# A change to a kernel

A Trainium2 kernel in raw Bass. Each change is traced through the code before it is run; then its result is given, and at the end why.

## The inputs

From the reference program:

~~~python
D_MODEL = 1024
BATCH = 1
SEQ = 1024
DEPTH = 1
DEC_BATCH = 8
DEC_SEQ = 4
PAST_LEN = 8192
PAGE_SIZE = 128
H_A = 4
HD_A = 128
D_A = H_A * HD_A
CONV_W = 4
GDN_CHUNK = 64
H_B = 4
DH_B = 64
D_B = H_B * DH_B
SGU_CHUNK = 128
H_C = 4
N_C = 64
D_C = H_C * N_C
RANK_W = 64
RANK_A = 64
RANK_G = 128
D_MIX = D_A + D_B + D_C
AB_SPLITS = (D_A, D_A, D_A, D_A, H_A, H_A, D_B, D_B)
C_SPLITS = (D_C, D_C, D_C, RANK_W, RANK_A, RANK_G)
C_OFF = sum(AB_SPLITS)
N_C_IN = sum(C_SPLITS)
N_IN = C_OFF + N_C_IN
N_GROUPS = 4
EXPERTS_PER_GROUP = 4
N_EXPERTS = N_GROUPS * EXPERTS_PER_GROUP
TOP_K_IN_GROUP = 2
D_FF_E = 512
NORM_EPS = 1e-6
LN_EPS = 1e-5
GN_EPS = 64e-5
kernel_name = "hymba_style_gdn_sgu_rwkv7_hmoe_step"
~~~

The reference program's inputs, by name, type and shape:

~~~text
x_prompt: float32 [1, 1024, 1024]
x_sample: float32 [8, 4, 1024]
state_gdn: float32 [1, 8, 4, 128, 128]
state_gdn_conv: float32 [1, 8, 3, 1536]
state_rwkv: float32 [1, 8, 4, 64, 64]
state_rwkv_shift: float32 [1, 8, 1024]
norm_mix: float32 [1, 1024]
norm_ffn: float32 [1, 1024]
norm_final: float32 [1024]
w_in: float32 [1, 1024, 3592]
gdn_conv_w: float32 [1, 4, 1536]
gdn_a_log: float32 [1, 4]
gdn_dt_bias: float32 [1, 4]
gdn_norm_w: float32 [1, 128]
sgu_ln_w: float32 [1, 256]
sgu_ln_b: float32 [1, 256]
sgu_w: float32 [1, 4, 128, 128]
sgu_b: float32 [1, 4, 128]
rwkv_mu: float32 [1, 1024]
rwkv_w0: float32 [1, 256]
rwkv_w_up: float32 [1, 64, 256]
rwkv_a0: float32 [1, 256]
rwkv_a_up: float32 [1, 64, 256]
rwkv_g_up: float32 [1, 128, 256]
rwkv_k_k: float32 [1, 256]
rwkv_k_a: float32 [1, 256]
rwkv_r_k: float32 [1, 4, 64]
rwkv_ln_w: float32 [1, 256]
rwkv_ln_b: float32 [1, 256]
w_out: float32 [1, 1024, 1024]
router_group_w: float32 [1, 1024, 4]
router_group_b: float32 [1, 4]
router_expert_w: float32 [1, 1024, 16]
router_expert_b: float32 [1, 16]
expert_w_gate: float32 [1, 16, 1024, 512]
expert_w_up: float32 [1, 16, 1024, 512]
expert_w_down: float32 [1, 16, 512, 1024]
~~~

## The kernel

This version passes the check below. Parts that the changes do not touch are left out, as marked.

~~~python
from contextlib import ExitStack
import math
import numpy as np
import concourse.bass as bass
from concourse import mybir
ds = bass.ds
F32 = mybir.dt.float32
U32 = mybir.dt.uint32
I32 = mybir.dt.int32
ALU = mybir.AluOpType
ACT = mybir.ActivationFunctionType
AX_X = mybir.AxisListType.X
P = 128
D = 1024
KD = D // P
SEQ = 1024
NT = SEQ // P
NB, TB = 8, 4
NS = NB * TB
NTOK = SEQ + NS
NEXT = NTOK + NB
TILES = NT + 1
CH = 352
H = 4
HA = 128
HC = 64
CW = 4
DA, DB, DC = H * HA, H * HC, H * HC
NIN = 4 * DA + 2 * H + 2 * DB + 3 * DC + 64 + 64 + 128
COL_GATE = 4 * DA
COL_U = COL_GATE + 2 * H
COL_C = COL_U + 2 * DB
NORM_EPS, LN_EPS, GN_EPS, L2_EPS = 1e-6, 1e-5, 64e-5, 1e-6
LNEXP = "natural_log_exp_and_others"
SILU = "silu_and_others"
DECAY = -math.exp(-0.5)
ROWS = {}
_at = 0
for _n, _r in (("norm_mix", 8), ("norm_ffn", 8), ("gdn_conv_w", 48), ("rwkv_mu", 8), ("rwkv_w0", 2), ("rwkv_a0", 2),
               ("rwkv_k_k", 2), ("rwkv_k_a", 2), ("rwkv_r_k", 2), ("rwkv_ln_w", 2), ("rwkv_ln_b", 2),
               ("gdn_norm_w", 1)):
    ROWS[_n] = (_at, _r)
# ... lines 43 to 49 stand in the diff
MOE_SEMS = "g0 g1 g2 d0 d1 d2 r0 r1 r2 r3 st ix xg xTp xT gu silu he hT down acc y0 y1 y2 y3".split()
FIN_SEMS = "w x0 x1 x2 x3 x4 x5 x6 x7 x8 ones rstd y out".split()
GATE_PE = {"columns": 1, "transposes": 2, "sums": 3, "rows": 4}
GATE_ACT = {"columns": 1, "exps": 2, "decays": 3, "rows": 4}
GATE_DVE = {"inputs": 1, "ready": 2, "sums": 3, "decays": 4}
NEAR_OUT = {"rows_A": 16, "inverse_A": 32, "rows_C": 48, "inverse_C": 64}
ROWS_SLOT, SLOTS, RING = 32, 96, 4
RESIDUAL_AT, ROUTE_SIZE = 2496, 448
SPARE = ROWS_SLOT * RING
ROUNDS = (SLOTS + 1) // RING + 1
TABLE = ROUNDS * RING + RING
ROUND = 1.5 * 2.0 ** 23
NE, NG, EPG, FF = 16, 4, 4, 512
def tokens(t):
    return t * P
class Names(dict):
    __getattr__ = dict.__getitem__
class Ctx:
    def __init__(self, nc, stack):
        self.nc, self.stack = nc, stack
    def sb(self, name, *shape, dt=F32):
        return self.stack.enter_context(self.nc.sbuf_tensor(name, list(shape), dt))
def bc(ap, axis, n):
    u = ap.unsqueeze(axis)
    shape = list(u.shape)
# ... lines 75 to 83 left out
def make_ident(pool, m, s):
    pool.memset(m.ident[:], 0.0)
    pool.drain()
    pool.affine_select(out=m.ident[:], in_=m.ident[:], compare_op=ALU.not_equal, fill=1.0, base=0, pattern=[[-1, P]],
                       channel_multiplier=1).then_inc(s.consts, 1)
BLOCKS = [slice(32 * b, 32 * b + 32) for b in range(4)]
def make_masks(pool, m, s):
# ... lines 91 to 130 left out
    g.nop().then_inc(s.consts, 1)
def build(nc, A, O, debug=None):
    with ExitStack() as root:
        root.enter_context(nc.allow_non_contiguous_dma(reason="small transposed parameters and state rows"))
        def sems(prefix, names):
            return Names(**{n: root.enter_context(nc.semaphore(prefix + n)) for n in names})
        s = Names(**{n: nc.alloc_semaphore(name="s_" + n) for n in SEMS})
        ps = root.enter_context(nc.psum_tensor("ps", [P, 8, 512], F32))
        C = Ctx(nc, root)
        m = Names()
        m.ident, m.ones, m.causal, m.blk64 = (C.sb(n, P, P) for n in ("ident", "ones", "causal", "blk64"))
# ... lines 142 to 145 left out
        vecs = C.sb("vecs", P, NROWS)
        m.omka = C.sb("one_minus_ka", P, 2)
# ... lines 148 to 155 left out
        Q = Ctx(nc, persist)
        qkv = Q.sb("qkv", P, 12, NTOK)
        zg = Q.sb("zg", P, 4, NTOK)
        ub = Q.sb("ub", P, 2, NTOK)
        cb = Q.sb("cb", P, 8, NTOK)
        lw = Q.sb("lw", P, 2, NTOK)
        bb = Q.sb("bb", P, 2, NTOK)
        def vec(name, i=0, n=1):
            a = ROWS[name][0] + i
            return vecs[:, a:a + n]
        pre = [Q.sb(f"pre_{u}", P, 3 + SEQ + NB * (3 + TB)) for u in range(2)]
        kk = [pre[c][:, 0:NTOK] for c in range(2)]
# ... lines 168 to 172 left out
        LATE = 14592
        vbn = place("vbn", 0, P, 2, NTOK)
# ... lines 175 to 179 left out
        hT = place("hT", 4032, P, KD, NEXT)
        wbuf = [place(f"w_in_{u}", 12544 + 1024 * u, P, KD, P) for u in range(2)]
        wg = place("w_gate_cols", LATE, P, KD, 32)
        cst = place("conv_state_T", LATE + 256, P, 12, NB * 3)
# ... lines 184 to 189 left out
        ssq = place("mix_ssq", LATE + 2232, P, TILES, 2)
# ... lines 191 to 195 left out
        tmpA, tmpC = place("step_A", 3136, P, 240), place("step_C", 3520, P, 240)
        early_at = (1024, 1536, LATE, LATE + 1984)
        eac = [place(f"early_acum_{u}", o, P, 2, P) for u, o in enumerate(early_at)]
        eax = [place(f"early_aexc_{u}", o + 256, P, 2, P) for u, o in enumerate(early_at)]
        edm, endm = place("early_mid", LATE + 2752, P, 2, NT), place("early_minus_mid", LATE + 2768, P, 2, NT)
        norm_rows = nc.dram_tensor("norm_rows", [2, H, NTOK], F32, kind="Internal").ap()
        near = {x: nc.dram_tensor(f"near_rows_{x}", [P, NT * H, 32], F32, kind="Internal").ap() for x in "AC"}
        near_inv = {x: nc.dram_tensor(f"near_inverse_rows_{x}", [P, 32, 32], F32, kind="Internal").ap() for x in "AC"}
        gc_rows = nc.dram_tensor("log_decay_rows", [NT * H, P], F32, kind="Internal").ap()
        gc_sample = nc.dram_tensor("sample_log_decay_rows", [H, NS], F32, kind="Internal").ap()
        pairs = [("u0", "u1")] + [(f"q{j}", f"q{j + 1}") for j in range(0, 12, 2)]
        order = ["v0", "v1"] + ["c2", "c3", "tails", "c6", "c7", "c0"] \
            + [f"l{j}" for j in range(6)] + ["c1", "c4", "c5", "z0", "z1", "z2", "z3"]
        shift_order = [int(b[1:]) for b in order if b[0] == "c"]
        heads_of = [range(4, 8), range(4)]
        at = {b: n for n, b in enumerate(order)}
        weighted = ["v0", "v1"] + [b for pair in pairs for b in pair] + [b for b in order if b[0] in "cz"]
        base = {"v": COL_U + DB, "u": COL_U, "q": 0, "c": COL_C, "z": 3 * DA}
        rows = lambda i: P if i < NT else NS
        x_in = [s[f"x{i}"] for i in range(TILES)]
        w_in = (s.w0, s.w1)
        stage = qkv[:].rearrange("p a n -> p (a n)")
        rowtab = stage[0:NROWS, 0:P]
        cs_in = stage[0:NB * 3, 640:640 + 3 * DA]
# ... lines 220 to 226 stand in the diff
        shift = [zflat[:, 0:1 + SEQ], shift1[:]]
        spread = [[cb[:, 0], cb[:, 1], cb[:, 4], cb[:, 5]], [lw[:, 0], lw[:, 1], bb[:, 0], bb[:, 1]]]
        sq, rs, dtmp = acc[0], acc[1], zflat[:, 1 + SEQ:1 + SEQ + NTOK]
        kc_part = dtmp
        XB = 3 + SEQ
        cbf, vbf = cb[:].rearrange("p a n -> p (a n)"), vbn[:].rearrange("p a n -> p (a n)")
        vc = cbf[:, 0:TILES * DB].rearrange("p (t h d) -> p t h d", h=H, d=HC)
        sqv = cbf[:, TILES * DB:2 * TILES * DB].rearrange("p (t h d) -> p t h d", h=H, d=HC)
        tails_rows = vbf[0:3 + NB * 3, 0:3 * DA]
        free_at = 2 * TILES * DB
        sguw = cbf[:, free_at:free_at + H * P].rearrange("p (h n) -> p h n", h=H)
        last_rows = cbf[0:1 + NB, free_at + H * P:free_at + H * P + D]
        gt = cbf[:, free_at:free_at + 256 + NS]
        KH, TH, SUB = KD // 2, NTOK // 2, NTOK // 4
        A11, A12, A21, A22 = (hT[:, a:a + KH, t:t + TH] for t in (0, TH) for a in (0, KH))
        S1, S2, S3, S4 = (b.rearrange("p a n -> p (a n)").rearrange("p (k n) -> p k n", k=KH) for b in (lw[:], bb[:], zg[:, 0:2, :], cb[:, 6:8, :]))
        two_blocks = lambda a: [a[:, u * D:u * D + D].rearrange("p (k c) -> p k c", c=P) for u in range(2)]
        qf = qkv[:].rearrange("p a n -> p (a n)")
        w_pair = [two_blocks(qf[:, 2 * NTOK:4 * NTOK]), two_blocks(qf[:, 8 * NTOK:10 * NTOK]), [w[:] for w in wbuf], two_blocks(qf[:, 8 * NTOK:10 * NTOK]),
                  [w[:] for w in wbuf], two_blocks(cbf[:, 0:2 * NTOK]), two_blocks(cbf[:, 2 * NTOK:4 * NTOK])]
        four_sums = lambda a: [x[:, u * 512:u * 512 + 512].rearrange("p (k c) -> p k c", c=P) for x in a for u in range(2)]
        t_pair = [four_sums(pre), four_sums((qkv[:, 10, :], qkv[:, 11, :]))]
        dst_pair = [ub[:, 0:2, :]] + [qkv[:, j:j + 2, :] for j in range(0, 12, 2)]
        window = [pre[u][:, D:D + NB * (3 + TB)] for u in range(2)]
# ... lines 251 to 269 left out
        g = Names(qkv=qkv, zg=zg, ub=ub, cb=cb, lw=lw, bb=bb, kk=kk, vec=vec, g_all=g_all, beta_all=beta_all,
                            gcum=gcum, kdf=kdf, gl_all=gl_all, glS=glS)
        x_first = place("residual_first", RESIDUAL_AT + NT * D, P, D)
        early = sems("pre_", "zz z s w x0 out final".split())
        prompt_sems = Names(**{n: nc.alloc_semaphore(name="tp_" + n) for n in PROMPT_SEMS})
        prompt = prompt_stage(place, LATE, x_first, nc, A, O, prompt_sems, s, at["z3"] + 1, early, ps, m, g, gc_rows, near_inv)
        with nc.Block() as block:
            @block.sync
            def _(sp):
                def load_x(i):
                    src = A["x_prompt"][0, i * P:i * P + P, :] if i < NT else A["x_sample"].rearrange("b t d -> (b t) d")
                    sp.dma_start(x[i][0:rows(i), :], src).then_inc(x_in[i], 16)
# ... lines 282 to 291 left out
                for n, (r0, r) in ROWS.items():
# ... lines 293 to 299 left out
                    if n != "norm_mix":
                        sp.dma_start(rowtab[r0:r0 + r, :], src).then_inc(s.cs, 16)
                sp.dma_start(cs_in, A["state_gdn_conv"].rearrange("o b j c -> (o b j) c")).then_inc(s.cs, 16)
                sp.dma_start(hp_in, A["state_rwkv_shift"][0]).then_inc(s.cs, 16)
                sp.dma_start(sguw, A["sgu_w"][0].rearrange("h t s -> t h s")).then_inc(s.small, 16)
                for dst, src in (
# ... lines 306 to 312 left out
                    sp.dma_start(dst, src).then_inc(s.small, 16)
                sp.wait_ge(s.consts, CONSTS["wgz"])
                sp.dma_start(wg[:, :, 0:2 * H], A["w_in"][0, :, COL_GATE:COL_U].rearrange("(k p) c -> p k c", p=P)).then_inc(s.small, 16)
                def decays_in():
                    sp.wait_ge(s.gate_act, GATE_ACT["rows"])
                    sp.dma_start(gc_rows, gcr[:]).then_inc(s.gco, 16)
                    sp.dma_start(gc_sample, gcs[:]).then_inc(s.gco, 16)
                    sp.wait_ge(s.gco, 32)
                    for r in BLOCKS:
                        sp.dma_start(decA[r], gc_rows[:, r].partition_broadcast(32)).then_inc(s.decay_in, 16)
                def to_instances(x, n, rows, inv):
                    sp.wait_ge(s.near_rows, n)
                    sp.dma_start(near[x], rows[:]).then_inc(s.near_out, 16)
                    sp.wait_ge(s.near_out, NEAR_OUT["rows_" + x])
                    for r in BLOCKS:
                        sp.dma_start(inv[r], near[x][r].rearrange("j n i -> n j i")).then_inc(s.near_in, 16)
                def norms_by_head(n):
                    sp.wait_ge(s.rs, n + 1)
                    sp.dma_start(norm_rows[n], acc[n][0:P:32, :]).then_inc(s.rs_out, 16)
                    sp.wait_ge(s.rs_out, 16 * (n + 1))
                    sp.wait_ge(s.rs_in, 16 * H * n)
                    for i in range(H):
                        sp.dma_start(spread[n][i], norm_rows[n, i].partition_broadcast(P)).then_inc(s.rs_in, 16)
                def load_pair(p):
                    for u in range(2):
# ... lines 338 to 343 stand in the diff
                load_pair(2)
                for p in range(3, 5):
                    sp.wait_ge(s.prod, product(p - 2, 1, "M3"))
                    load_pair(p)
                sp.wait_ge(s.vout, 3)
                sp.wait_ge(s.rows_out, 16)
                load_pair(5)
                load_pair(6)
                for j in range(16, len(weighted)):
                    b = weighted[j]
                    if j < 18:
                        sp.wait_ge(s.prod, product(4, 1, "M3"))
                        sp.wait_ge(w_in[j % 2], 16 * (j // 2))
                    else:
                        sp.wait_ge(s.pj, at[weighted[j - 2]] + 1)
                    load_w(j)
                    if b == "c2":
                        decays_in()
                    if b == "c3":
                        norms_by_head(0)
                    if b == "c6":
                        norms_by_head(1)
                    if b == "c7":
                        to_instances("A", 1, LcA, invA)
                    if b == "z0":
# ... lines 369 to 379 left out
            def _(pool):
                make_ident(pool, m, s)
                pool.memset(wg[:], 0.0).then_inc(s.consts, 1)
                make_masks(pool, m, s)
                for b in range(NB):
                    for h in range(H):
                        pool.dma_start(m.sguS[TB * b:TB * b + TB, h, TB * b:TB * b + TB],
                                       A["sgu_w"][0, h, 0:TB, 0:TB].rearrange("t s -> s t")).then_inc(s.samp_w, 16)
# ... lines 388 to 402 left out
                pool.wait_ge(s.samp_w, 16 * NB * H)
                pool.tensor_tensor(m.sguS[:], m.sguS[:], bc(m.causal4[:], 1, H), ALU.mult).then_inc(s.consts, 1)
                weight_sums(2)
                pool.wait_ge(s.shc, 2)
                pool.dma_start(O["shift_prompt"].rearrange("o b d -> (o b) d"), last_rows[0:1, :]).then_inc(s.shift_out, 16)
                pool.dma_start(O["shift_sample"].rearrange("o b d -> (o b) d"), last_rows[1:1 + NB, :]).then_inc(s.shift_out, 16)
# ... lines 409 to 411 left out
                               vc[0:NS, NT].rearrange("p h d -> p (h d)")).then_inc(s.rows_out, 16)
                tiles = lambda a: a[:, 0:NT, :].rearrange("p t h -> p (t h)")
                for p in range(4, 7):
                    weight_sums(p)
                pool.wait_ge(s.decay_in, 16 * 4)
                pool.wait_ge(s.gate_dve, GATE_DVE["sums"])
                pool.tensor_tensor(decA[:], decA[:], bc(tiles(gcum), 2, 32), ALU.subtract)
                pool.drain()
                pool.tensor_scalar(decA[:], decA[:], 0.0, None, ALU.min).then_inc(s.decay, 1)
                pool.wait_ge(s.near_exp, 1)
                pool.tensor_tensor(decA[:], decA[:], bc(tiles(beta_all), 2, 32), ALU.mult)
                pool.drain()
                pool.tensor_tensor(decA[:], decA[:], bc(m.after32[:], 1, NT * H), ALU.mult).then_inc(s.decay, 1)
                pool.wait_ge(s.ev, at["tails"] + 1)
                pool.dma_start(O["gdn_conv_prompt"][0, 0], tails_rows[0:3, :]).then_inc(s.out_c, 16)
                pool.dma_start(O["gdn_conv_sample"].rearrange("o b j c -> (o b j) c"), tails_rows[3:27, :]).then_inc(s.out_c, 16)
                pool.wait_ge(s.shift_out, 32)
                pool.wait_ge(s.rows_out, 16)
                pool.wait_ge(s.out_c, 32)
                pool.wait_ge(s.near_in, 16 * 4)
                for j in range(1, 31):
                    near_step(pool, invA, tmpA, j)
                pool.nop().then_inc(s.invA, 1)
                prompt.pool_tiles(pool)
            @block.tensor
# ... lines 437 to 457 stand in the diff
                    begin(b)
                    for c in range(3):
                        if between:
                            between(c)
                        last = chunk(b, c)
                    last.then_inc(s.pj, 1)
                def seven_products(p, ch):
                    (wa, wb), (t1, t2, t3, t4) = w_pair[p], t_pair[p % 2]
                    b11, b21, b12, b22 = (w[:, a:a + KH, :] for w in (wa, wb) for a in (0, KH))
                    x = slice(ch * SUB, ch * SUB + SUB)
                    def multiply(name, w, a):
                        n = product(p, ch, name)
                        chunk_of, back = divmod(n - 7, 7)
                        if n <= 6:
                            pe.wait_ge(s.ev, 1 + (n - 1) // 3)
                        elif back == 0:
                            pe.wait_ge(s.copied, chunk_of + 1)
                        else:
                            pe.wait_ge(s.half_add, 6 * chunk_of + back)
                        for k in range(KH):
                            last = pe.matmul(of_product(p, ch, name), w[:, k, :], a[:, k, x], start=k == 0, stop=k == KH - 1)
                        last.then_inc(s.prod, 1)
                    if ch == 0:
                        for u in range(2):
                            pe.wait_ge(w_in[u], 16 * (p + 2))
# ... lines 483 to 502 left out
                def last_tokens(half):
                    for k in range(4):
                        last = pe.transpose(ps[0:1 + NB, 7, k * P:k * P + P], hT[:, 4 * half + k, SEQ - 1:NTOK:TB], m.ident[:])
                    last.then_inc(s.shT, 1)
                def values(i):
                    t0, k, n = batches[i]
                    for j in range(k):
                        for c in range(2):
                            last = pe.transpose(ps[0:n, 6 + j // 2, (j % 2) * DB + c * P:(j % 2) * DB + c * P + P],
                                                vbn[:, c, tokens(t0 + j):tokens(t0 + j) + n], m.ident[:])
                    last.then_inc(s.vT, 1)
                def mix(i):
                    t0, k, n = batches[i]
                    pe.wait_ge(s.vn, i + 1)
                    if i == 2:
                        pe.wait_ge(s.consts, CONSTS["sguS"])
                    if i >= 1:
                        pe.wait_ge(s.vout, i)
                    w = sguT if n == P else m.sguS
                    for j in range(k):
                        for h in range(H):
                            last = pe.matmul(ps[64 * (h % 2):64 * (h % 2) + 64, 6 + j // 2, (j % 2) * 256 + (h // 2) * P:(j % 2) * 256 + (h // 2) * P + n],
                                             vc[0:n, t0 + j, h, :], w[0:n, h, :], start=True, stop=True)
                    last.then_inc(s.mix, 1)
                pe.wait_ge(s.consts, CONSTS["ident"])
                for k in range(10):
                    pe.matmul(ps[:, 2, 0:P], m.ident[:], m.ident[:], start=True, stop=True)
# ... lines 530 to 544 stand in the diff
                for b in range(12):
                    pe.transpose(ps[:, 3, 24 * b:24 * b + 24], cs_in[:, b * P:b * P + P], m.ident[0:24, 0:24])
# ... lines 547 to 556 stand in the diff
                for h in range(H):
                    last = pe.transpose(ps[:, 6, h * P:h * P + P], sguw[:, h, :], m.ident[:])
                last.then_inc(s.sgT, 1)
                last_tokens(0)
                pe.wait_ge(s.hT, TILES + 2)
                seven_products(0, 0)
                pe.wait_ge(s.sgTd, 1)
                pe.wait_ge(s.shc, 1)
                values(0)
                seven_products(0, 1)
                pe.wait_ge(s.vc, 1)
                values(1)
                seven_products(1, 0)
                pe.wait_ge(s.vc, 2)
                values(2)
                seven_products(1, 1)
                last_tokens(1)
                g_p = g_all[:, 0:NT, :].rearrange("p t h -> p (t h)")
                def gate_columns():
                    pe.wait_ge(s.small, 16 * 11)
                    pe.wait_ge(s.vout, 3)
                    for k in range(KD):
                        for c in range(4):
                            pe.matmul(ps[NS * c:NS * c + NS, 6, 0:256], wg[:, k, :], hT[:, k, 256 * c:256 * c + 256], start=(k == 0), stop=(k == KD - 1))
                    for k in range(KD):
                        last = pe.matmul(ps[0:NS, 6, 256:256 + NS], wg[:, k, :], hT[:, k, SEQ:NTOK], start=(k == 0), stop=(k == KD - 1))
# ... lines 583 to 602 left out
                pe.wait_ge(s.shc, 2)
# ... lines 604 to 625 left out
                def part(n, *cs):
                    def parts():
                        if n == 0 and cs[0] == 0:
                            pe.wait_ge(s.gate_act, GATE_ACT["rows"])
                        if n == 3 and cs[0] == 0:
                            pe.wait_ge(s.near_read, 1)
                        for c in cs:
# ... lines 633 to 666 left out
                last.then_inc(s.pj, 1)
# ... lines 668 to 671 left out
                for j, (wt, lo, hi, blk, c0) in enumerate((
# ... lines 673 to 678 left out
                    last.then_inc(s.pj, 1)
# ... lines 680 to 682 left out
                def columns_z3(c):
# ... lines 684 to 688 left out
                    for k in range(KD):
                        last = pe.matmul(ps[:, (4, 5, 4)[c], 0:CH], wbuf[weighted.index("z3") % 2][:, k, :], hT[:, k, c * CH:c * CH + CH],
# ... lines 691 to 694 left out
            def _(act):
                act.dma_start(rowtab[0:KD, :], A["norm_mix"].rearrange("o (r p) -> (o r) p", p=P)).then_inc(s.rows, 16)
                act.preload_act_table_set(LNEXP)
                def stats(i):
                    n = rows(i)
                    act.wait_ge(x_in[i], 16)
                    act.activation(junk[0:n, :], x[i][0:n, :], ACT.Square, accum_out=ssq[0:n, i, 0:1])
                    act.drain()
                    act.activation(ssq[0:n, i, 1:2], ssq[0:n, i, 0:1], ACT.Ln, scale=1.0 / D, bias=NORM_EPS)
                    act.drain()
                    act.activation(ssq[0:n, i, 0:1], ssq[0:n, i, 1:2], ACT.Exp, scale=-0.5).then_inc(s.rstd, 1)
                def out(b, dst, f, bias=0.0):
                    act.wait_ge(s.pj, at[b] + 1)
# ... lines 708 to 726 left out
                def out_shift(j):
                    b, n = f"c{j}", shift_order.index(j)
                    buf, bufS = shift[n % 2], shiftS[n % 2][:]
                    act.wait_ge(s.pj, at[b] + 1)
# ... lines 731 to 737 left out
                def squares(n):
                    act.wait_ge(s.shift_out, 32)
# ... lines 740 to 744 left out
                def square(c):
                    act.wait_ge(s.kr, c + 1)
                    act.wait_ge(s.rs_out, 32)
                    act.activation(sq, kk[c], ACT.Square).then_inc(s.sq, 1)
                def norm_logs(n, *cs):
# ... lines 750 to 752 left out
                    for c in cs:
# ... lines 754 to 806 left out
                act.wait_ge(s.gate_pe, GATE_PE["rows"])
# ... lines 808 to 826 left out
                act.wait_ge(s.pj, at["tails"] + 1)
# ... lines 828 to 840 left out
                for j in range(2):
                    out(f"l{j}", lw[:, j, :], ACT.Sigmoid, vec("rwkv_w0", j))
                for j in range(2):
                    out(f"l{2 + j}", bb[:, j, :], ACT.Sigmoid, vec("rwkv_a0", j))
                act.wait_ge(s.pj, at["l5"] + 1)
                for j in range(2):
                    out(f"l{4 + j}", cb[:, 6 + j, :], ACT.Copy)
                act.preload_act_table_set(LNEXP)
                for e in range(4):
                    early_exps(e)
                out_shift(1)
                for e in range(4, NT):
                    early_exps(e)
                out_shift(4)
                out_shift(5)
                act.wait_ge(s.mixd, 8)
                act.wait_ge(s.kc, 2)
                out("z0", zg[:, 0, :], ACT.Silu)
                act.preload_act_table_set(LNEXP)
                prompt.act_first(act)
                out("z1", zg[:, 1, :], ACT.Silu)
                act.wait_ge(s.nrm_done, 10)
                out("z2", zg[:, 2, :], ACT.Silu)
                def out_z3(c):
                    act.wait_ge(s.zt, c + 1)
                    act.activation(zg[:, 3, c * CH:c * CH + CH], ps[:, (4, 5, 4)[c], 0:CH], ACT.Silu).then_inc(s.zte, 1)
                prompt.act_tiles(act, out_z3)
                prompt.act_last(act)
            @block.vector
            def _(dve):
# ... lines 871 to 903 stand in the diff
                dve.drain()
                dve.tensor_tensor(S2, S1, A11, ALU.subtract)
                dve.drain()
                dve.tensor_tensor(S4, A12, S2, ALU.subtract).then_inc(s.hT, 1)
                dve.wait_ge(s.consts, CONSTS["masks"])
                dve.wait_ge(s.sgT, 1)
                dve.tensor_tensor(sguT[:], ps[:, 6, :].rearrange("p (h t) -> p h t", h=H), bc(m.causal[:], 1, H), ALU.mult).then_inc(s.sgTd, 1)
                def last_tokens(half):
                    dve.wait_ge(s.shT, half + 1)
                    dve.tensor_copy(last_rows[:, half * 512:half * 512 + 512], ps[0:1 + NB, 7, :]).then_inc(s.shc, 1)
                def of_batch(i, a):
                    t0, k, n = batches[i]
                    return a[0:n, t0:t0 + k].rearrange("p t h d -> p (t h) d")
                def stat(i, a):
                    t0, k, n = batches[i]
                    return st4[0:n, a, t0:t0 + k, :].rearrange("p t h -> p (t h)")
                def centre(i):
                    t0, k, n = batches[i]
                    src = ps[0:n, 6:8, :].rearrange("p a (h d) -> p (a h) d", d=HC)[:, 0:k * H, :]
                    mu, var, c3, s3 = stat(i, 0), stat(i, 1), of_batch(i, vc), of_batch(i, sqv)
                    dve.wait_ge(s.vT, i + 1)
                    dve.tensor_reduce(mu, src, AX_X, ALU.add)
                    dve.drain()
                    dve.tensor_scalar(mu, mu, 1.0 / HC, None, ALU.mult)
                    dve.drain()
# ... lines 929 to 980 left out
                def conv(j):
                    x, u = qkv[:, j, :], j % 2
                    dve.drain()
                    by_seq = x[:, SEQ:NTOK].rearrange("p (b t) -> p b t", t=TB)
                    dve.tensor_copy(tails[:, j, 0:3], x[:, SEQ - 3:SEQ])
                    dve.tensor_copy(tails[:, j, 3:27].rearrange("p (b j) -> p b j", j=3), by_seq[:, :, 1:TB])
                    dve.tensor_copy(smp(window[u], 0, 3 + TB, 0, 3), cst[:, j, :].rearrange("p (b j) -> p b j", j=3))
# ... lines 988 to 990 left out
                    dve.tensor_scalar(acc[u], x, vec("gdn_conv_w", 12 * (CW - 1) + j), None, ALU.mult)
                    a_s = acc[u][:, SEQ:NTOK].rearrange("p (b t) -> p b t", t=TB)
                    for k in range(CW - 1):
                        wv, d = vec("gdn_conv_w", 12 * k + j), CW - 1 - k
# ... lines 995 to 998 left out
                def shifted(j):
                    buf, bufS = shift[shift_order.index(j) % 2], shiftS[shift_order.index(j) % 2][:]
                    dve.wait_ge(s.ev, at[f"c{j}"] + 1)
                    mu = vec("rwkv_mu", j)
                    cur, prv = buf[:, 1:1 + SEQ], buf[:, 0:SEQ]
                    cur_s, prv_s = smp(bufS, 0, 1 + TB, 1, 1 + TB), smp(bufS, 0, 1 + TB, 0, TB)
                    d_s = dtmp[:, SEQ:NTOK].rearrange("p (b t) -> p b t", t=TB)
# ... lines 1006 to 1010 left out
                    dve.scalar_tensor_tensor(cb[:, j, SEQ:NTOK].rearrange("p (b t) -> p b t", t=TB), d_s, mu, cur_s,
                                             ALU.mult, ALU.add).then_inc(s.mixd, 1)
                def removal_key(c):
                    dve.drain()
                    dve.tensor_scalar(kk[c], cb[:, 2 + c, :], vec("rwkv_k_k", c), None, ALU.mult).then_inc(s.kr, 1)
                def normed(n):
                    dve.wait_ge(s.rs_in, 64 * (n + 1))
# ... lines 1018 to 1068 left out
                def early_decays(e):
# ... lines 1070 to 1072 left out
                    if e == 2:
                        dve.wait_ge(s.pj, at["tails"] + 1)
# ... lines 1075 to 1084 left out
                def early_keys(e):
                    a, b = eac[e % 4], eax[e % 4]
                    dve.wait_ge(s.near_exp, e + 2)
                    dve.tensor_tensor(a[:], a[:], bb[:, :, e * P:e * P + P], ALU.mult)
# ... lines 1089 to 1103 left out
                dve.wait_ge(s.small, 16 * 11)
# ... lines 1105 to 1166 left out
                for c in range(2):
                    dve.scalar_tensor_tensor(kc_part, bb[:, c, :], vec("rwkv_k_a", c), cb[:, 2 + c, :], ALU.mult, ALU.mult)
                    dve.drain()
                    dve.scalar_tensor_tensor(cb[:, 2 + c, :], cb[:, 2 + c, :], m.omka[:, c:c + 1], kc_part, ALU.mult, ALU.add).then_inc(s.kc, 1)
                    dve.drain()
                dve.drain()
                for n in range(2):
                    last = dve.tensor_tensor(bb[:, n, :], bb[:, n, :], kk[n], ALU.mult)
# ... lines 1175 to 1197 left out
                dve.wait_ge(s.pj, at["l5"] + 1)
# ... lines 1199 to 1210 left out
        h2_rows = nc.dram_tensor("h2_rows", [NTOK + SPARE, D], F32, kind="Internal").ap()
        sum_rows = nc.dram_tensor("sum_rows", [NTOK + SPARE, D], F32, kind="Internal").ap()
# ... lines 1213 to 1218 left out
YA YC mA mC UA UC uA uC tfA tfC trv vtok trk kdec ks X xq xc pp pc vn vnew dz y1 yc z zp dS o sqo og Sup osum rs ymu yd sqy yvar yrs bon xb bv odA odC
stT fin""".split()
def prompt_stage(place, late, x_first, nc, A, O, s, pr, z3, early, ps, m, g, gc_rows, near_inv):
# ... lines 1222 to 1232 left out
    S, XA, vnew = sb("S", P, H, P), sb("XA", P, H, P), sb("vnew", P, H, P)
# ... lines 1234 to 1260 left out
    def pool_tiles(pool):
# ... lines 1262 to 1269 left out
        def keys(e):
# ... lines 1271 to 1276 left out
            pool.tensor_tensor(KB[:, :, 1, :], g.bb[:, :, cols(e)], e2[:], ALU.mult).then_inc(s.rkb, 1)
# ... lines 1278 to 1298 left out
        pool.wait_ge(pr.pj, z3 - 1)
# ... lines 1300 to 1303 left out
        for t in range(-1, NT):
# ... lines 1305 to 1312 left out
            if u < NT:
# ... lines 1314 to 1316 left out
                if t >= 0:
                    pool.wait_ge(s.ks, t + 1)
# ... lines 1319 to 1325 left out
            if t >= 0:
                pool.tensor_tensor(rk[:], g.cb[:, 0:2, cols(t)], g.cb[:, 2:4, cols(t)], ALU.mult)
                pool.drain()
                pool.tensor_tensor(rk[:], rk[:], bc(g.vec("rwkv_r_k", 0, 2), 2, P), ALU.mult).then_inc(s.bon, 1)
# ... lines 1330 to 1333 left out
            if t >= 0:
# ... lines 1335 to 1340 left out
                for j in range(2):
                    pool.tensor_scalar(yd[:, j, :], yd[:, j, :], g.vec("rwkv_ln_w", j), g.vec("rwkv_ln_b", j), ALU.mult, ALU.add)
# ... lines 1343 to 1349 left out
    def pe_tiles(pe, columns_z3):
# ... lines 1351 to 1356 left out
        for t in range(-1, NT):
# ... lines 1358 to 1361 left out
            if state:
# ... lines 1363 to 1371 left out
                last.then_inc(s.ks, 1)
# ... lines 1373 to 1682 left out
    def dve_tiles(dve):
# ... lines 1684 to 1697 left out
        for t in range(-1, NT):
# ... lines 1699 to 1701 left out
            if state:
                dve.wait_ge(s.ks, now)
# ... lines 1704 to 1743 left out
            def gated():
                dve.wait_ge(s.sqo, now)
                dve.scalar_tensor_tensor(g.zg[:, :, cols(t)], bank(6), g.vec("gdn_norm_w"), g.zg[:, :, cols(t)], ALU.mult, ALU.mult).then_inc(s.og, 1)
# ... lines 1747 to 1794 left out
    def sp_tiles(sp):
# ... lines 1796 to 1818 left out
        sp.dma_start(x_first[:], A["x_prompt"][0, 0:P]).then_inc(early.x0, 16)
# ... lines 1820 to 1836 left out
o y on ysc yn oT bon yT sout tokm vm sc dS Sup dz zadd zdec zo zof st_out w x0 x1 wr wrn out x2 h2 h2p hT hTd h2o0 h2o1 lp lpc lg lgd rs chosen tot rank
exd ex row rw slot id table once xs xsT hTs sq4 sm4""".split()
def sample_views(g):
    S = [g.qkv[:, 8 + h, 0:SEQ].rearrange("p (b v) -> p b v", b=NB) for h in range(H)]
# ... lines 1841 to 1845 left out
def row_choice_views(g):
    n, ub, bb = 2 * TILES, *(b[:].rearrange("p a n -> p (a n)") for b in (g.ub, g.bb))
    return ub[:, 0:n * ROWS_SLOT].rearrange("p (a n) -> p a n", n=ROWS_SLOT), bb[:, 0:n * TABLE].rearrange("p (a n) -> p a n", n=TABLE)
def output_stage(nc, A, O, s, pre, moe_sems, ps, m, g, x_first, route, h2_rows, sum_rows, gc_sample):
    wo = g.qkv[:, 0:KD, 0:D]
    S, zin, Z = sample_views(g)
    vm = g.bb[:, 0, 0:SEQ].rearrange("p (b v) -> p b v", b=NB)
    tokm = g.bb[:, 1, 0:SEQ].rearrange("p (x b v) -> p x b v", x=2, b=NB)
# ... lines 1854 to 1856 left out
    sm = slice(SEQ, NTOK)
    order = list(range(NT - 1)) + [NT, NT - 1]
    rows = lambda i: P if order[i] < NT else NS
# ... lines 1860 to 1865 left out
    with ExitStack() as st:
        T = Ctx(nc, st)
# ... lines 1868 to 1874 left out
        ssq = T.sb("ffn_ssq", P, TILES, 2)
# ... lines 1876 to 1940 left out
        with nc.Block() as block:
            @block.sync
            def _(sp):
# ... lines 1944 to 1946 left out
                sp.dma_start(xy[:, 1, :], A["x_prompt"][0, P:2 * P]).then_inc(s.x0, 16)
# ... lines 1948 to 1952 left out
                sp.dma_start(xy[:, 2:NT, :], A["x_prompt"][0, 2 * P:SEQ].rearrange("(t p) d -> p t d", p=P)).then_inc(s.x1, 16)
                for c in range(4):
                    sp.dma_start(xq[c4[c]].rearrange("p (b d) -> p b d", d=32), quarters(A["x_sample"].rearrange("b t d -> (b t) d"))[c]).then_inc(s.xs, 16)
                def out_rows(i):
# ... lines 1957 to 1963 left out
                    sp.dma_start(h2_rows[where(i), :], h2[i % 2][0:rows(i), :]).then_inc((s.h2o0, s.h2o1)[i % 2], 16)
                    sp.dma_start(sum_rows[where(i), :], x_tile(i)).then_inc(s.xo, 16)
                for i in range(6):
                    out_rows(i)
                    if i == 0:
                        sp.wait_ge(s.zeros, 1)
                        for spare_of in (h2_rows, sum_rows):
                            sp.dma_start(spare_of[NTOK:NTOK + SPARE, :].rearrange("p (c f) -> p c f", c=4), bc(zero_rows, 1, 4)).then_inc(s.xo, 16)
# ... lines 1972 to 1990 left out
            def _(pool):
# ... lines 1992 to 2009 left out
                pool.tensor_tensor(KB[:, :, 1, :], g.bb[:, :, sm], e2[:], ALU.mult).then_inc(s.krb, 1)
# ... lines 2011 to 2047 left out
            def _(pe):
                def project(i, half, ks=range(KD)):
                    n = rows(i)
                    if i >= 1 and ks[0] == 0:
                        pe.wait_ge(s.x2, 2 * (i - 1) + half + 1)
                    for k in ks:
                        last = pe.matmul(ps[0:n, half, :], mix[k][:, where(i)], wo[:, k, half * 512:half * 512 + 512], start=(k == 0), stop=(k == KD - 1))
                    if ks[-1] == KD - 1:
                        last.then_inc(s.out, 1)
                def project_sample():
                    pe.wait_ge(s.x2, 2 * (SAMPLE - 1) + 1)
# ... lines 2059 to 2063 left out
                def squares_of_quarters():
                    pe.wait_ge(s.sm4, 1)
                    pe.wait_ge(s.sq4, 1)
                    pe.matmul(ps[:, 1, 0:1], by_group(same_row), ssq[:, SAMPLE, 0:1], start=True, stop=True).then_inc(s.xsT, 1)
                def transposes(i, halves=(0, 1)):
                    n = rows(i)
                    if i == LAST:
                        pe.wait_ge(s.zof, 1)
                    elif i >= 1:
                        pe.wait_ge(s.hT, i)
                        pe.wait_ge(s.lgd, i)
                    for a in halves:
                        pe.wait_ge(s.x2, 2 * i + a + 1)
# ... lines 2077 to 2079 left out
                def router(i, halves=(0, 1)):
                    n = rows(i)
                    if i == 0:
                        pe.wait_ge(s.wrn, 1)
                    for a in halves:
# ... lines 2085 to 2089 left out
                        else:
                            pe.wait_ge(s.hT, transposed(i))
# ... lines 2092 to 2095 left out
                def logits(i):
                    n = rows(i)
# ... lines 2098 to 2320 left out
            def _(act):
                def norm(i):
                    n, u = rows(i), i % 2
                    act.wait_ge(s.x2, 2 * i + 2)
                    if i >= 2:
                        act.wait_ge((s.h2o0, s.h2o1)[u], 16 * (i // 2))
                    act.activation(h2[u][0:n, :], x_tile(i), ACT.Square, accum_out=ssq[0:n, i, 0:1])
                    act.drain()
                    act.activation(ssq[0:n, i, 1:2], ssq[0:n, i, 0:1], ACT.Ln, scale=1.0 / D, bias=NORM_EPS)
                    act.drain()
                    act.activation(ssq[0:n, i, 0:1], ssq[0:n, i, 1:2], ACT.Exp, scale=-0.5).then_inc(s.rs, 1)
# ... lines 2332 to 2334 left out
                    act.activation(h2[u][0:n, :].rearrange("p (c b d) -> p b c d", c=4, d=32), x_tile(i).rearrange("p (b c d) -> p b c d", c=4, d=32),
                                   ACT.Copy, scale=ssq[0:n, i, 0:1]).then_inc(s.h2, 1)
                def norm_sample():
                    i = SAMPLE
                    u = i % 2
                    act.wait_ge(s.x2, 2 * i + 2)
                    act.wait_ge((s.h2o0, s.h2o1)[u], 16 * (i // 2))
                    act.activation(h2[u][:, 0:QD], xq, ACT.Square, accum_out=ssq[:, i, 0:1]).then_inc(s.sq4, 1)
                    act.wait_ge(s.xsT, 1)
                    act.activation(ssq[:, i, 1:2], ps[:, 1, 0:1], ACT.Ln, scale=1.0 / D, bias=NORM_EPS)
                    act.drain()
                    act.activation(ssq[:, i, 0:1], ssq[:, i, 1:2], ACT.Exp, scale=-0.5).then_inc(s.rs, 1)
                    act.drain()
                    act.activation(h2[u][:, 0:QD], xq, ACT.Copy, scale=ssq[:, i, 0:1]).then_inc(s.h2, 1)
                def parts_out(i):
                    n = rows(i)
# ... lines 2351 to 2353 left out
                def to_channels(i):
                    n, u = rows(i), i % 2
# ... lines 2356 to 2360 left out
                    last.then_inc(s.hT, 1)
# ... lines 2362 to 2436 left out
            def _(dve):
                def residual(i, half):
                    n = rows(i)
# ... lines 2440 to 2444 left out
                    dve.tensor_tensor(x, x, ps[0:n, half, :], ALU.add).then_inc(s.x2, 1)
                def sample_rows():
                    dve.wait_ge(s.xs, 16 * 4)
                    dve.wait_ge(s.out, 2 * SAMPLE)
                    dve.tensor_tensor(xq, xq, ps[:, 0, 0:QD], ALU.add).then_inc(s.x2, 2)
                    dve.wait_ge(s.x2, 2 * SAMPLE + 2)
                    dve.wait_ge(s.lp, SAMPLE - 1)
                    dve.transpose(g.kk[SAMPLE % 2][:, 0:QD], xq).then_inc(s.hTs, 1)
                def logits(i):
                    n, t = rows(i), order[i]
                    dve.wait_ge(s.lg, i + 1)
                    dve.wait_ge(s.rs, i + 1)
                    dve.scalar_tensor_tensor(L[0:n, t, :], ps[0:n, logit_bank(i), 0:W], ssq[0:n, i, 0:1], rb[0:n], ALU.mult, ALU.add).then_inc(s.lgd, 1)
# ... lines 2458 to 2460 left out
                dve.wait_ge(pre.x0, 16)
                residual(0, 0)
                for j in range(2):
                    last = dve.scalar_tensor_tensor(srk[:, j, :], g.cb[:, j, sm], g.vec("rwkv_r_k", j), g.cb[:, 2 + j, sm], ALU.mult, ALU.mult)
# ... lines 2465 to 2486 left out
                dve.wait_ge(s.x0, 16)
                residual(1, 0)
                dve.wait_ge(s.wr, 16 * 4)
                dve.tensor_tensor(wr[:], wr[:], bc(g.vec("norm_ffn", 0, KD), 2, 32), ALU.mult).then_inc(s.wrn, 1)
# ... lines 2491 to 2509 left out
                dve.tensor_scalar(spare[:], iota[:, 0:ROWS_SLOT], 4.0, 4.0 * NTOK, ALU.mult, ALU.add)
                dve.tensor_scalar(quad[:], quad[:], 1.0 - 4.0 * ROWS_SLOT, 4.0 * (NTOK + P - 1), ALU.mult, ALU.add)
# ... lines 2512 to 2520 left out
                dve.wait_ge(s.x1, 16)
# ... lines 2522 to 2542 left out
                dve.scalar_tensor_tensor(g.zg[:, :, sm], ps[:, 7, 0:P].rearrange("p (h n) -> p h n", h=H), g.vec("gdn_norm_w"), g.zg[:, :, sm], ALU.mult, ALU.mult)
                dve.wait_ge(s.yT, 1)
                dve.tensor_tensor(sbv[:], ps[:, 4, 256:256 + 2 * NS].rearrange("p (a n) -> p a n", a=2), g.cb[:, 4:6, sm], ALU.mult)
                for j in range(2):
                    dve.tensor_scalar(srk[:, j, :], ps[:, 5 + j, 256:256 + NS], g.vec("rwkv_ln_w", j), g.vec("rwkv_ln_b", j), ALU.mult, ALU.add)
# ... lines 2548 to 2618 left out
                dve.tensor_copy(h2T[LAST % 2][:, 4:8, 0:rows(LAST)], xT_of(LAST, 1)[:, :, 0:rows(LAST)]).then_inc(s.hTd, 1)
# ... lines 2620 to 2681 left out
def third_gate_up(g):
    spans, k0 = [], 0
    for b, n in ((g.lw, 2), (g.bb, 2), (g.ub, 2), (g.kk[0], 1), (g.kk[1], 1)):
# ... lines 2685 to 2694 left out
def experts(nc, A, O, s, f, ps, m, g, route, h2_rows, sum_rows):
    with ExitStack() as st:
        T = Ctx(nc, st)
# ... lines 2698 to 2702 left out
        xr, xT = (T.sb(n, P, KD, ROWS_SLOT) for n in ("slot_raw_T", "slot_T"))
# ... lines 2704 to 2717 left out
        ssq = T.sb("final_ssq", P, 2, TILES)
# ... lines 2719 to 2721 left out
        with nc.Block() as block:
# ... lines 2723 to 2810 left out
            def _(pe):
# ... lines 2812 to 2814 left out
                def gate_up(q, u, first=False):
# ... lines 2816 to 2818 left out
                    pe.wait_ge(s.xT, q + 1)
                    if not first:
                        pe.wait_ge(s.he, q)
                    for k in range(KD):
                        for c in range(4):
                            last = pe.matmul(gu_bank[c4[c], 0:2 * QF].rearrange("p (x b d) -> p x b d", x=2, d=32), xT[:, k, :],
                                             of_quarter(by_block[u][k], c), start=(k == 0), stop=(k == KD - 1))
                    last.then_inc(s.gu, 1)
                def down_before(q, u, loads):
                    pe.wait_ge(in_d[u], 16 * loads)
                    pe.wait_ge(s.hT, q)
# ... lines 2830 to 2853 left out
            def _(act):
# ... lines 2855 to 2878 left out
                for a, b in pairs_of_tiles:
                    for t in range(a, b):
                        act.wait_ge(x_in[t], 16)
                        act.activation(junk[0:n[t]], x[t][0:n[t]], ACT.Square, accum_out=ssq[0:n[t], 0, t:t + 1])
                        act.drain()
                    act.activation(ssq[:, 1, a:b], ssq[:, 0, a:b], ACT.Ln, scale=1.0 / D, bias=NORM_EPS)
                    act.drain()
                    act.activation(ssq[:, 0, a:b], ssq[:, 1, a:b], ACT.Exp, scale=-0.5).then_inc(f.rstd, 1)
            @block.vector
            def _(dve):
                nf = g.vec("norm_ffn", 0, KD)
                def rows_T(q, first=False):
                    dve.wait_ge(s.xg, q + 1)
                    if not first:
                        dve.wait_ge(s.xT, q)
                    dve.transpose(xr[:].rearrange("p k t -> p (k t)"), xg[:]).then_inc(s.xTp, 1)
                def channels(q):
                    dve.wait_ge(s.xTp, q + 2)
                    dve.tensor_tensor(xT[:], xr[:], bc(nf, 2, ROWS_SLOT), ALU.mult).then_inc(s.xT, 1)
                def hidden(q, first=False):
# ... lines 2899 to 2903 left out
                    dve.transpose(heT[:], he[:]).then_inc(s.hT, 1)
                dve.memset(ssq[:], 1.0).then_inc(f.ones, 1)
# ... lines 2906 to 2908 left out
                dve.scalar_tensor_tensor(other[:], route.token[:], 4.0 * NTOK - 0.5, other[:], ALU.is_ge, ALU.mult)
# ... lines 2910 to 2928 left out
                for t in range(TILES):
                    dve.wait_ge(x_in[t], 16)
                    dve.wait_ge(f.rstd, t // 2 + 1)
                    dve.scalar_tensor_tensor(x[t][0:n[t]], x[t][0:n[t]], ssq[0:n[t], 0, t:t + 1], wrow[0:n[t]], ALU.mult, ALU.mult).then_inc(f.y, 1)
_IN_NAMES = """x_prompt x_sample state_gdn state_gdn_conv state_rwkv state_rwkv_shift norm_mix norm_ffn norm_final w_in
gdn_conv_w gdn_a_log gdn_dt_bias gdn_norm_w sgu_ln_w sgu_ln_b sgu_w sgu_b rwkv_mu rwkv_w0 rwkv_w_up rwkv_a0
rwkv_a_up rwkv_g_up rwkv_k_k rwkv_k_a rwkv_r_k rwkv_ln_w rwkv_ln_b w_out router_group_w router_group_b
# ... lines 2936 to 2964 left out
~~~

## The check

Each version is built for the chip and then run in the instruction-level simulator with its race detector on. The run must end, and the outputs must be finite and agree with the reference within bounds. A version can fail by a data race, a semaphore race, a deadlock, NaN or inf, wrong values, a read of memory that it has not written, or a refusal by the build. The simulator fills memory that was never written with NaN and refuses most reads of bytes that still belong to an earlier tile. The race detector takes semaphore waits and drains, with what follows from them, as order. Queue order serves between TensorE's matmuls and transposes, except in the row-tile case below; on another engine it does not order a compute instruction's write after an earlier compute instruction's read, whatever the distance. It also counts as data races, when nothing orders them, two engines on one PSUM bank and 32-partition quadrant, reads included; two matmuls from different row tiles of one tiling mode into one bank and quadrant; and two Pool instructions in which different Q7 cores both read or both write the same 16 partitions, the cores being counted from each operand's start partition. A wait on an engine's compute instruction covers its earlier compute instructions. Most reads of SBUF or PSUM bytes last written under another tensor's name are refused, padding included.

## Change 1, to the kernel above

~~~diff
--- before.py
+++ after.py
@@ -43,7 +43,7 @@
     _at += _r
 NROWS = _at
 CONSTS = {"ident": 1, "wgz": 2, "masks": 3, "sguS": 4}
-SEMS = """consts rows cs small samp_w x0 x1 x2 x3 x4 x5 x6 x7 x8 rstd dg xT hT vec setupT sgT sgTd shT shc shift_out rs_out rs_in
+SEMS = """consts rows cs small samp_w x0 x1 x2 x3 x4 x5 x6 x7 x8 rstd xr xT hT vec setupT sgT sgTd shT shc shift_out rs_out rs_in
 w0 w1 pj ev vT vc var vr vn mix vout rows_out conv silu tails out_c sq nrm nrm_ln rs nrm_done mixd drv kr kc gate_pe gate_act gate_dve gco bk zt zte
 decay_in decay near_exp near_gram near_read near_rows near_out near_in invA invC esc ekr
 sums_w prod copied half_add""".split()
@@ -220,7 +220,6 @@
         hp_in = stage[0:NB, 2176:2176 + D]
         x = [stage[:, 3200 + i * D:3200 + (i + 1) * D] for i in range(NT)] + [zg[:, 1, 0:D]]
         junk = zg[:, 0, 0:D]
-        dg = [bb[:, 0, u * P:u * P + P] for u in range(2)]
         acc2 = zg[:, 2:4, :]
         acc = [acc2[:, u, :] for u in range(2)]
         zflat = zg[:].rearrange("p a n -> p (a n)")
@@ -338,6 +337,7 @@
                         sp.wait_ge(w_in[u], 16 * (p + 1))
                         load_w(2 + 2 * p + u, w_pair[p][u])
                 sp.wait_ge(s.xT, TILES)
+                sp.wait_ge(s.setupT, 2)
                 load_pair(0)
                 load_pair(1)
                 sp.wait_ge(s.pj, at["v1"] + 1)
@@ -437,21 +437,20 @@
             def _(pe):
                 def scaled_tile(i):
                     n, b = rows(i), 4 + 2 * (i % 2)
-                    pe.wait_ge(s.dg, i + 1)
+                    pe.wait_ge(s.xr, i + 1)
                     if i >= 2:
                         pe.wait_ge(s.hT, i - 1)
                     for k in range(KD):
-                        last = pe.matmul(ps[:, b + k // 4, (k % 4) * P:(k % 4) * P + n], x[i][0:n, k * P:k * P + P], dg[i % 2][0:n, 0:n],
-                                         start=True, stop=True)
+                        last = pe.transpose(ps[:, b + k // 4, (k % 4) * P:(k % 4) * P + n], x[i][0:n, k * P:k * P + P], m.ident[0:n, 0:n])
                     last.then_inc(s.xT, 1)
                 def begin(b):
                     j = weighted.index(b)
                     pe.wait_ge(w_in[j % 2], 16 * (j // 2 + 1))
                     if at[b] >= 2:
                         pe.wait_ge(s.ev, at[b] - 1)
-                def chunk(b, c):
+                def chunk(b, c, ks=range(KD)):
                     w, n = wbuf[weighted.index(b) % 2], CH + NB if b[0] == "c" and c == 2 else CH
-                    for k in range(KD):
+                    for k in ks:
                         last = pe.matmul(pbank(b)[:, c, 0:n], w[:, k, :], hT[:, k, c * CH:c * CH + n], start=(k == 0), stop=(k == KD - 1))
                     return last
                 def columns(b, between=None):
@@ -530,15 +529,19 @@
                 scaled_tile(0)
                 pe.wait_ge(s.rows, 16)
                 pe.transpose(ps[:, 3, 0:KD], rowtab[0:KD], m.ident[0:KD, 0:KD]).then_inc(s.setupT, 1)
-                for i in range(1, 4):
+                for i in range(1, 5):
                     scaled_tile(i)
                 begin("v0")
                 pe.wait_ge(s.hT, 3)
-                chunk("v0", 0)
-                for i in range(4, 7):
-                    scaled_tile(i)
+                chunk("v0", 0, range(4))
+                scaled_tile(5)
+                chunk("v0", 0, range(4, KD))
+                scaled_tile(6)
                 pe.wait_ge(s.hT, 6)
-                chunk("v0", 1)
+                chunk("v0", 1, range(4))
+                scaled_tile(7)
+                chunk("v0", 1, range(4, KD))
+                scaled_tile(NT)
                 pe.wait_ge(s.vec, 2)
                 pe.wait_ge(s.cs, 16 * (len(ROWS) + 1))
                 pe.transpose(ps[:, 3, 352:352 + NROWS], rowtab, m.ident[0:NROWS, 0:NROWS])
@@ -547,10 +550,7 @@
                 for k in range(KD):
                     last = pe.transpose(ps[:, 3, 288 + NB * k:288 + NB * k + NB], hp_in[:, k * P:k * P + P], m.ident[0:NB, 0:NB])
                 last.then_inc(s.setupT, 1)
-                for i in range(7, TILES):
-                    scaled_tile(i)
                 pe.wait_ge(s.hT, TILES)
-                pe.wait_ge(s.hT, TILES + 1)
                 chunk("v0", 2).then_inc(s.pj, 1)
                 columns("v1")
                 pe.wait_ge(s.small, 16 * 11)
@@ -871,33 +871,29 @@
                 dve.memset(st4[:], 1.0)
                 dve.drain()
                 dve.sem_inc(s.vec, 1)
-                def diagonal(i):
+                def normed_rows(i):
                     n = rows(i)
                     dve.wait_ge(s.rstd, i + 1)
-                    if i >= 2:
-                        dve.wait_ge(s.xT, i - 1)
-                    dve.tensor_scalar(dg[i % 2][0:n, 0:n], m.ident[0:n, 0:n], ssq[0:n, i, 0:1], None, ALU.mult).then_inc(s.dg, 1)
+                    dve.tensor_scalar(x[i][0:n, :], x[i][0:n, :], ssq[0:n, i, 0:1], None, ALU.mult).then_inc(s.xr, 1)
                 def channels(i):
                     n, b = rows(i), 4 + 2 * (i % 2)
                     dve.wait_ge(s.xT, i + 1)
                     dve.tensor_tensor(hT[:, :, tokens(i):tokens(i) + n], ps[:, b:b + 2, :].rearrange("p a (k n) -> p (a k) n", n=P)[:, :, 0:n],
                                       bc(vec("norm_mix", 0, KD), 2, n), ALU.mult).then_inc(s.hT, 1)
-                dve.wait_ge(s.consts, CONSTS["ident"])
-                diagonal(0)
+                normed_rows(0)
                 dve.wait_ge(s.setupT, 1)
                 dve.tensor_copy(vecs[:, 0:KD], ps[:, 3, 0:KD]).then_inc(s.vec, 1)
                 dve.drain()
                 for i in range(TILES):
                     if i + 1 < TILES:
-                        diagonal(i + 1)
+                        normed_rows(i + 1)
                     channels(i)
-                    if i == 6:
-                        dve.wait_ge(s.setupT, 2)
-                        dve.tensor_copy(vecs[:, KD:NROWS], ps[:, 3, 352 + KD:352 + NROWS])
-                        dve.drain()
-                        dve.tensor_scalar(m.omka[:], vec("rwkv_k_a", 0, 2), -1.0, 1.0, ALU.mult, ALU.add)
-                        dve.tensor_copy(hT[:, :, NTOK:NEXT], ps[:, 3, 288:288 + KD * NB].rearrange("p (k b) -> p k b", b=NB))
-                        dve.tensor_copy(cst[:].rearrange("p a b -> p (a b)"), ps[:, 3, 0:12 * 24]).then_inc(s.hT, 1)
+                dve.wait_ge(s.setupT, 2)
+                dve.tensor_copy(vecs[:, KD:NROWS], ps[:, 3, 352 + KD:352 + NROWS])
+                dve.drain()
+                dve.tensor_scalar(m.omka[:], vec("rwkv_k_a", 0, 2), -1.0, 1.0, ALU.mult, ALU.add)
+                dve.tensor_copy(hT[:, :, NTOK:NEXT], ps[:, 3, 288:288 + KD * NB].rearrange("p (k b) -> p k b", b=NB))
+                dve.tensor_copy(cst[:].rearrange("p a b -> p (a b)"), ps[:, 3, 0:12 * 24]).then_inc(s.hT, 1)
                 dve.drain()
                 dve.tensor_tensor(S1, A21, A22, ALU.add)
                 dve.tensor_tensor(S3, A11, A21, ALU.subtract)
~~~

### Trace

1. The hunks, in order.
- SEMS: `dg` becomes `xr`.
- The two `dg` views inside `bb` go.
- SP: `sp.wait_ge(s.setupT, 2)` is added before `load_pair(0)`.
- PE `scaled_tile`: waits `xr`, and transposes `x[i]` through `m.ident` instead of multiplying by a diagonal. `chunk` gains `ks`.
- PE set-up: tiles and halves of `v0` chunks interleave; tiles 7 and 8 move ahead of the set-up transposes in bank 3; `pe.wait_ge(s.hT, TILES + 1)` goes.
- DVE: `normed_rows` scales `x[i]` in place; the wait on `consts` goes; the set-up copies out of bank 3 move from inside the loop (after `i == 6`) to after it.

2. In-place scaling. ACT reads `x[i]` in `stats(i)` (Square), drains, and its third activation increments `rstd`. DVE waits `rstd >= i + 1` before writing `x[i]`, and ACT had itself waited on `x_in[i]`. So the DMA write and the Square read both precede the overwrite. `x[8]` is `zg[:, 1]` and `junk` is `zg[:, 0]`, which are disjoint. The `[P, 1]` scalar `ssq[0:n, i, 0:1]` comes through the same `rstd`. PE reads after `xr >= i + 1`. Closed.

3. Identity. In the set-up DVE no longer reads `m.ident`, so losing its `consts` wait costs nothing there. PE keeps `pe.wait_ge(s.consts, CONSTS["ident"])` before the warm-up matmuls. For tile 8, n = 32, and `m.ident[0:32, 0:32]` fits. The operands are fp32 in SBUF and the output is fp32 in PSUM; eight transposes of at most 128 columns fill two banks. Legal.

4. Could the new order deadlock? Tile 4 waits `xr >= 5` and `hT >= 3`. DVE issues `normed_rows(4)` at loop trip i = 3, after `channels(2)`, and `channels(2)` needs only `xT >= 3`. The vecs copy needs `setupT >= 1`, which PE raises after tile 0. Tile 5 waits `xr >= 6` (trip 4, after `channels(3)`, which needs `xT >= 4`). Tile 8 waits `xr >= 9` and `hT >= 7`: trip 7 issues `normed_rows(8)` after `channels(6)`, needing `xT >= 7`. The last `channels(8)` needs `xT >= 9`, given before the set-up transposes. No cycle.

5. Tile banks. Tile i uses banks 4,5 (even) or 6,7 (odd). Tile i waits `hT >= i - 1`, which is `channels(i - 2)`. All `hT` increments up to 9 are now channels in order: tile 8 waits 7, that is `channels(6)`, the same banks. Closed by `pe.wait_ge(s.hT, i - 1)`.

6. Split chunks. `v0` chunk 0 reads columns 0 to 351, tiles 0 to 2, behind `hT >= 3`. Chunk 1 reads 352 to 703, tiles 2 to 5, behind `hT >= 6`. Chunk 2 reads 704 to 1055, behind `hT >= 9`. Between the halves PE writes the tile banks, not the chunk's. The Trainium skill's PSUM page says a `first_mm` clears bits over its own 2 KiB bank only, so the partial sums survive if the banks differ.

7. The staging area. `w_pair[0]` starts at column 2 * 1056 = 2112 of the qkv view, over the end of `cs_in` (640 to 2175) and all of `hp_in` (2176 to 3199). With the set-up transposes now after tile 8, `xT >= 9` no longer covers their reads. The added `sp.wait_ge(s.setupT, 2)` does: the second increment is on the last `hp_in` transpose.

8. The `hT` counts. Before, the set-up copy gave increment 8 and `channels(8)` gave 10. Now `channels(8)` gives 9, the set-up gives 10, and S4 gives 11. `pe.wait_ge(s.hT, TILES + 2)` still means S4. The extra columns `hT[:, :, NTOK:NEXT]` are first needed by the c blocks, after that. `last_tokens(0)` reads columns 1023 to 1055, covered by 9.

9. The removed wait. What did `hT >= 10` also order? Before, it followed the DVE copies that read bank 3: `vecs[:, KD:NROWS]` from `ps[:, 3, 352 + KD:...]`, the `hT` tail, and `cst` from `ps[:, 3, 0:288]`. Now those copies carry increment 10, and PE passes at 9. PE then issues `chunk("v0", 2)` and `columns("v1")`. Does either write bank 3?

10. `pbank` is defined in lines left out, so the banks have to come from printed use. `at["v1"]` is 1, so `begin` has no `ev` wait, and `v1` must use three banks apart from `v0`'s. Right after `columns("v1")`, PE transposes `sguw` into bank 6, and `last_tokens(0)` writes bank 7, with no printed wait for `v1` to be evacuated. So neither `v0` nor `v1` can occupy 6 or 7. Six banks out of 0 to 5 are then all of them, bank 3 included. `multiply` agrees: the first three products wait `ev >= 1`, the next three `ev >= 2`, that is, three banks per block. `v0` chunks run while tiles use 4 and 5, so `v0` is most simply 0 to 2 and `v1` 3 to 5.

11. Is there another order between the bank 3 reads and that write? `begin("v1")` waits `w_in[1] >= 16`, a weight load that needs nothing from these copies. `pj` from chunk 2 goes outward from PE. The next waits, `small` and later `hT >= 11`, come after `columns("v1")`. DVE waits `setupT >= 2` and then reads all 128 partitions of bank 3 while PE may be writing columns 0 to 351 of it. With `v1` on 3 to 5, its chunk 0 in bank 3 follows only `hT >= 9`. The wait for the copies is gone, and the copies come after increment 9 on DVE's queue.

12. The Trainium skill's PSUM page states that a TensorE write and a VectorE read of one bank and quadrant at once is an error whichever columns are touched. The check counts it as a data race, and a write into the bytes of `cst` and the `hT` tail before they are read would also spoil values. The remaining accesses (S1 to S4 over `lw`, `bb`, `zg`, `cb`) follow `xT >= 9` through `channels(8)`.

13. Weighing: scaling, staging and counts hold. The bank 3 reuse by the `v1` columns has lost the only printed wait that ordered it after the DVE copies. The race detector should meet that on any schedule, before any comparison of values. The residual doubt is the unseen `pbank`. The forecast is a data race on PSUM bank 3.

Verdict before the run: it fails with a data race (chance of passing: 7 in 100).

### Result

The version failed with a data race.

~~~text
PsumBankConflict: PSUM bank conflict (core 0): DVE READ(ps) and the earlier PE WRITE(ps) both use PSUM bank 3, partitions 0-31, and nothing orders them: the earlier instruction is PE instruction #129 and engine DVE is only synchronized with PE instructions through #120.
Prior Instruction I-1159 :  PE Matmult wait:S[s_w1]>=16 out=[dt.float32@ps_set+1536:[[4096, 128], [1, 352]]] in=[dt.float32@hT_set:[[8512, 128], [1, 352]], dt.float32@w_in_1_set:[[1024, 128], [1, 128]]] start_tensor_calc=True stop_tensor_calc=False tile_size=(128, 128) tile_position=(0, 0) 
Current Instruction I-4816 : DVE TensorCopy wait:S[s_setupT]>=2 out=[dt.float32@vecs_set+8:[[87, 128], [1, 79]]] in=[dt.float32@ps_set+1896:[[4096, 128], [1, 79]]] 
~~~

## Trying a fix

Steps 9 to 11 found this fault. The message confirms it: PE #129, waiting only `w1` >= 16, writes 352 columns at `ps_set+1536`, bank 3, while the 79-column copy into `vecs` reads `ps_set+1896`. `columns("v1")` must wait for `hT` 10, its start being `v1`'s first bank 3 write.

~~~diff
--- before.py
+++ after.py
@@ -553,4 +553,5 @@
                 pe.wait_ge(s.hT, TILES)
                 chunk("v0", 2).then_inc(s.pj, 1)
+                pe.wait_ge(s.hT, TILES + 1)
                 columns("v1")
                 pe.wait_ge(s.small, 16 * 11)
~~~

The tenth `hT` increment sits on the last of the three DVE copies out of bank 3, so the wait orders all of them before `v1` writes. It cannot close a cycle: those copies need only `setupT` 2, raised earlier on PE, and chunk 2 of `v0` likely stays in bank 2. Scaling in place, interleaving and the late set-up remain. The remaining risk is a second fault in left-out lines that read the moved tables or the staging area. Chance of passing: 88 in 100.

The patched version passed the check.

The run confirms that this wait orders `v1` after the bank 3 reads; the patched version was not run on a chip. The patch cures the fault. It gives up only overlap between `columns("v1")` and the copies. The old place before `chunk("v0", 2)` would also serve. The forecast's "need only `setupT` 2" is short: the copies also follow `channels(8)`, which waits `xT` 9. Its bank 2 for `v0` guesses at the left-out `pbank`.

## Why change 1 failed

Rule, from the check and the PSUM page: two engines on one bank and quadrant need an order, whatever the columns. Before the change the copies carried `hT` increment 8, so `pe.wait_ge(s.hT, TILES)` before `chunk("v0", 2)` already supplied it, and the wait for `TILES + 1` after it did too. The change moved the copies to increment 10, past the kept wait for 9, and removed the wait for 10.

On a chip, by the PSUM page, such an overlap raises `PSUM_COLLISION` and corrupts reads; `v1` chunk 0 also overwrites the 288 columns that `cst` needs. Not run on a chip.

The trace in hindsight. The forecast was right, and for the real cause. Steps 9 to 11 decided it, and they hold. Step 13 is wrong to call the lost wait the only printed one that ordered `v1` after the copies: in the old code the wait for `TILES`, which is kept, did so as well, and it stopped covering the copies only because they moved from increment 8 to 10. Step 10 rested on the left-out `pbank`; its placement of `v1` at 3 to 5 was inferred from printed use, and the message confirms bank 3 for the first chunk of `v1`. Step 6 likewise left the chunk banks conditional, and the patched version passed with the interleaved halves kept.

Step 12 speaks of a write into "the bytes of `cst` and the `hT` tail". The first chunk covers columns 0 to 351; `cst` is 0 to 287 and the tail 288 to 351, so that holds on recount.

To carry over. When a PE wait is removed, or another engine's PSUM reads are moved later, find which semaphore value those reads now carry and check that the next TensorE write into that bank and quadrant is ordered after them, by a wait for that value or by another order.
